# A change to a kernel

A Trainium2 kernel in raw Bass. Each change is traced through the code before it is run; then its result is given, and at the end why.

## The inputs

From the reference program:

~~~python
D_MODEL = 1024
BATCH = 1
SEQ = 1024
DEPTH = 1
ATT_HEAD_DIM = 64
D_ATT = D_MODEL // 2
N_ATT_HEADS = D_ATT // ATT_HEAD_DIM
D_CONV = D_MODEL // 2
N_CONV_GROUPS = 8
CONV_WIDTH = 31
Q_BLOCK = 128
LN_EPS = 1e-5
GATE_INIT_STD = 0.02
DEEPNORM_ALPHA = (2 * DEPTH) ** 0.25
DEEPNORM_BETA = (8 * DEPTH) ** -0.25
IN_WIDTHS = (D_ATT, D_ATT, D_ATT, D_ATT, D_CONV, D_CONV, D_CONV, D_MODEL, D_MODEL)
D_IN = sum(IN_WIDTHS)
_first_inputs = first_inputs
_narrow_inputs = first_inputs
DEPTH_2 = 2
NORM_EPS = 1e-5
N_EVEN = (DEPTH_2 + 1) // 2
N_ODD = DEPTH_2 // 2
POOL_WINDOWS = (2, 4, 8, 16)
N_POOL_GROUPS = len(POOL_WINDOWS)
POOL_WIDTH = D_MODEL
POOL_GC = POOL_WIDTH // N_POOL_GROUPS
CONV_WIDTH_2 = D_MODEL
CONV_K = 3
EVEN_WIDTH = POOL_WIDTH + CONV_WIDTH_2
EVEN_IN = POOL_WIDTH + 3 * CONV_WIDTH_2 + EVEN_WIDTH
HEAD_DIM = 64
N_HEADS = D_MODEL // HEAD_DIM
N_KV_HEADS = 2
GROUP = N_HEADS // N_KV_HEADS
ATTN_WIDTH = N_HEADS * HEAD_DIM
WINDOW = 128
CHUNK = 64
def setup_inputs(seed=0):
    out = dict(first_inputs(seed))
    for name, value in second_inputs(seed + 1).items():
        if name != "x":
            out[name + "_2"] = value
    for name, value in third_inputs(seed + 2).items():
        if name != "x":
            out[name + "_3"] = value
    return out
def setup_inputs(seed=0):
    import zlib
    import numpy as np
    out = dict(_drawn_inputs(seed))
    spreads = {}
    factors = {'b_out_odd_2': 8.0, 'conv_b_3': 2.735, 'ple_norm_w_3': 4.041}
    for name, (base, spread) in spreads.items():
        noise = np.random.default_rng([zlib.crc32(name.encode()), seed]).standard_normal(out[name].shape)
        drawn = base * np.exp(spread * noise) if base else spread * noise
        out[name] = __import__('jax').numpy.asarray(drawn.astype(out[name].dtype))
    for name, factor in factors.items():
        out[name] = (out[name] * factor).astype(out[name].dtype)
    return out
~~~

## The kernel

This version passes the check below. Parts that the changes do not touch are left out, as marked.

~~~python
from contextlib import ExitStack
import numpy as np
import concourse.bass as bass
from concourse import mybir
from concourse.alu_op_type import AluOpType as ALU
F32 = mybir.dt.float32
FR = mybir.dt.float32r
I32 = mybir.dt.int32
ACT = mybir.ActivationFunctionType
M, A_, SUB, MAX, MIN = ALU.mult, ALU.add, ALU.subtract, ALU.max, ALU.min
KB = 256
S = 1024
# ... lines 13 to 55 left out
    def bank(self, *key):
        return self.bank_of[key] if self.live else self.bank_of.get(key, 0)
class Post:
    def __init__(self, book, e, engine):
        self.book, self.e, self.engine = book, e, engine
        self.count, self.seen, self.latest = {}, {}, None
    def up(self, name, *ix, also=(), by=1):
        sem = SEM_OF.get(name, name)
        n = self.count[sem] = self.count.get(sem, 0) + by
        self.latest = (sem, n)
        for key in ((name,) + ix, *also):
            if self.book.live:
                assert self.book.at[key] == (sem, n), key
            else:
                assert not self.book.checked or key not in self.book.at, key
                self.book.at[key] = (sem, n)
        return self.book.sem(sem, self.engine), by
# ... lines 73 to 78 left out
        self.book.at[(label, self.engine)] = self.latest
    def wait_ge(self, *key):
        if not self.book.live:
            return
        name, n = self.book.at[key]
        if self.seen.get(name, 0) < n:
            self.seen[name] = n
            self.e.wait_ge(self.book.sems[name], n)
    def own(self):
        name, n = self.latest
        if self.book.live and self.seen.get(name, 0) < n:
            self.seen[name] = n
            self.e.wait_ge(self.book.sems[name], n)
# ... lines 92 to 98 left out
        bank = self.ids[self.n % len(self.ids)]
        self.n += 1
        before = [event for b in range(bank, bank + self.width) for event in self.free.get(b, ())]
# ... lines 102 to 106 left out
        self.book, self.start, self.next, self.use, self.done = book, start, 0, 0, 0
# ... lines 108 to 146 left out
def shape_constants():
# ... lines 148 to 153 left out
    put("ident", p == i)
# ... lines 155 to 158 left out
    for m in range(128):
# ... lines 160 to 162 left out
        elif d < 16:
# ... lines 164 to 175 left out
def build(nc, ap, out):
    ctx = ExitStack()
    with ctx:
# ... lines 179 to 182 left out
        psum = ctx.enter_context(nc.psum_tensor("psum", [128, 8, 512], F32))
# ... lines 184 to 188 left out
        book = Book(lambda name: ctx.enter_context(nc.semaphore(name)))
        def view(at, *shape):
# ... lines 191 to 197 left out
            elif len(shape) == 3:
# ... lines 199 to 204 left out
        C_AT = 104.5
        cols = view(C_AT, NCOLS)
        ident = view(C_AT + 1.5, 128)
# ... lines 208 to 216 left out
        def row_in(name):
            a, k = ROW_AT[name]
            return ap["rows"][0:1, a:a + k].broadcast_to([128, k])
# ... lines 220 to 247 left out
        def weave(*gens):
            alive = [True] * len(gens)
            while any(a and g[2] for a, g in zip(alive, gens)):
                for k, (g, n, _) in enumerate(gens):
# ... lines 252 to 269 left out
        KA, KSW, V2, COS, SIN = view(72, S), view(76, S), view(80, 8, 128), view(84, S), view(88, S)
# ... lines 271 to 275 left out
        PRU, PTU = [view(84 + 4 * i, 4, 256) for i in range(3)], [view(96 + 4 * i, 2, 512) for i in range(2)]
        STU = [view(104 + i / 16, 12) for i in range(3)]
# ... lines 278 to 292 left out
        def places(at):
            here = [at]
            def get(*shape):
                n = 1
                for x in shape:
                    n *= x
                a = here[0]
                here[0] += n / 256
                return view(a, *shape)
            return get, here
        get, here = places(8.0625)
        PWr, PWi = get(32, 9), get(32, 9)
        Fr, Fi = get(7, 32), get(7, 32)
        Are, Aim, DT5, ARG, NR, NI, RCP, T1s, T2s, EC, ES = [get(32) for _ in range(11)]
        Bre, Bim, Cre, Cim, Bbr, Bbi = [get(4, 16) for _ in range(6)]
        Gr, Gi = get(4, 128), get(4, 128)
        Xa, Xb = get(4, 144), get(4, 144)
        CAr, CAi = get(4, 9, 16), get(4, 9, 16)
        kk_at = here[0]
        KK = get(8, 128)
# ... lines 313 to 319 stand in the diff
        DTt, ACS, ETOT = view(PH_AT + 1.5, 8, 16), view(PH_AT + 2.0, 8, 16), view(PH_AT + 2.5, 8, 16)
        AA, DEC = view(PH_AT + 3.0, 8, 16), view(PH_AT + 3.5, 8, 16)
        get, here = places(40)
        RAW3 = [get(515), get(515)]
        BTs, CTs = [get(S), get(S)], [get(S), get(S)]
        XD3, BM3, XDD3 = [get(256), get(256)], [get(128), get(128)], [get(256), get(256)]
        DD3, EX3 = [get(4, 128), get(4, 128)], [get(4, 128), get(4, 128)]
        ST3 = get(256)
        SG3 = [get(512) for _ in range(3)]
        assert here[0] <= 80.0625, here[0]
# ... lines 330 to 345 left out
        def b32(x, n):
            return x.rearrange("p (a u) -> p a u", u=1).broadcast_to([128, 32, n])
        def lanes_of(e_, x):
            return x[:, 4 * e_:4 * e_ + 4].rearrange("p (a b) -> p a b", b=1).broadcast_to([128, 4, 16])
        def up4(x, n):
            return x.rearrange("p a (u c) -> p a u c", u=1).broadcast_to([128, 4, n, 16])
        def pw4(e_, x, lo, hi, rev=False):
# ... lines 353 to 355 left out
            return v.rearrange("p a (b u) -> p a b u", u=1).broadcast_to([128, 4, hi - lo, 16])
# ... lines 357 to 360 left out
        def m1_args(e_):
            return (g4(Gr), g4(Gi), pw4(e_, PWr, 0, 8, True), pw4(e_, PWi, 0, 8, True), up4(Bbr, 8), up4(Bbi, 8),
                    x4(Xa, 8), x4(Xb, 8))
        def ca_args(e_):
            return (CAr, CAi, pw4(e_, PWr, 0, 9), pw4(e_, PWi, 0, 9), up4(Cre, 9), up4(Cim, 9), x4(Xa, 9), x4(Xb, 9))
# ... lines 366 to 383 left out
        def tensor_program(e, w):
# ... lines 385 to 387 left out
            def take(ring, key, *freed):
                bank, before = ring.turn(*freed)
                book.bank_of[key] = bank
                for event in before:
                    w.wait_ge(*event)
                return bank
# ... lines 394 to 402 left out
            def tp(o, in_):
                n = in_.shape[0]
                return e.transpose(o, in_, ident[0:n, 0:n])
            def proj_cm(name, pre, src, c0, nblk, ring, freed, x=None, fine=False, base=0):
                for m in range(base, base + nblk):
                    at = c0 + 128 * (m - base)
                    u, hl = load_w(src[0:1024, at:at + 128], 8, 128)
                    for half in range(2):
                        key = (name,) + pre + (m, half)
                        bank = take(ring, key, *freed(m, half))
# ... lines 413 to 425 left out
            def proj_tm(name, pre, src, c0, n, ring, freed, x=None, tiles=range(8), ready=None):
# ... lines 427 to 429 left out
                for tile in tiles:
                    key = (name,) + pre + (tile,)
                    bank = take(ring, key, *freed(tile))
# ... lines 433 to 450 left out
            def proj_th(name, pre, src, c0, half, freed, x=None):
                tiles = range(4 * half, 4 * half + 4)
                banks = [0] * 4
                for p in range(4):
# ... lines 455 to 457 left out
                    for j, tile in enumerate(tiles):
                        key = (name,) + pre + (tile,)
                        if p == 0:
                            banks[j] = take(pb, key, *freed(tile))
# ... lines 462 to 474 left out
            def proj_first(blocks, x, turn, at):
                us = [load_w(src, 8, 128) for _, src, _ in blocks]
                for n in range(8):
# ... lines 478 to 482 left out
                    bank = take(pb, key, *blocks[i][2](half))
# ... lines 484 to 492 left out
            def proj_small(name, pre, r0, nblk, src, freed, ready):
                for m in range(0, nblk, 2):
                    r = book.raw_of.get((name,) + pre + (m,), 0)
                    wt = raw(r, 4, 256)
                    for b in range(2):
                        for half in range(2):
                            key = (name,) + pre + (m + b, half)
                            bank = take(pb, key, *freed(m + b, half))
# ... lines 501 to 508 left out
            def turn_half(stage, gap_tiles, hf):
                for kb in range(8):
                    key = ("turn", stage, kb, hf)
                    bank = take(pb, key, ("x", stage, kb, hf))
# ... lines 513 to 533 left out
            def scores(k):
# ... lines 535 to 539 left out
                for c, to in keys_of(k):
                    banks = [take(sbk[h], ("sc", k, h, c), ("att_p", k, h, c)) for h in range(2)]
# ... lines 542 to 547 left out
                    if last:
                        for h in range(2):
                            e.matmul(psum[:, banks[h], to - c - 128:to - c], ident, mneg, start=False, stop=True).then_inc(
                                *w.up("sc", k, h, c))
            def turned(k, h):
                for c, to in keys_of(k):
                    bank = take(tbk, ("att_tp", k, h, c), ("att_t", k, h, c))
# ... lines 555 to 558 left out
            def values(k):
                hp, qb = PAIRS[k]
                bank = take(obk, ("att_o", k), ("att_z", k))
# ... lines 562 to 582 left out
            def ln():
                for half in range(2):
                    bank = take(qkb, ("ln_mean", half), ("ln_sub", half, 3))
# ... lines 586 to 590 left out
                for half in range(2):
                    bank = take(qkb, ("ln_var", half), ("ln_rs", half))
# ... lines 593 to 599 left out
                for half in range(2):
                    bank = take(qkb, ("ln_row", half), ("ln_out", half, 3))
                    w.wait_ge("ln_rc", half)
                    for j in range(4):
                        r = LRS[half][:, j:j + 1].broadcast_to([128, 128])
                        t = e.matmul(psum[:, bank, tile_of(j)], r, ident, start=True, stop=True)
# ... lines 606 to 621 left out
            w2 = ap["w_in_even_2"]
            xs = view(24, 4, S)
            turn_half("ev", xs, 0)
            proj_first([(("z2_ps", 8 + m - m % 2, m % 2), w2[:, 5120 + 128 * m:5248 + 128 * m],
# ... lines 626 to 643 stand in the diff
                    for k in range(4):
                        for i, (b, a) in enumerate(((Bbr, CAr), (Bbi, CAi))):
                            for hf in range(2):
                                lo = slice(64 * hf, 64 * hf + 64)
# ... lines 648 to 662 left out
            for g in range(4):
                run(proj_cm("u2_ps", (g,), w2, 256 * g, 2, pb, lambda m, half: [("u2", g, m, half)]))
                run(proj_cm("z2_ps", (2 * g,), w2, 4096 + 256 * g, 2, pb, lambda m, half: [("z2", 2 * g, m, half)]))
                for m in range(2):
                    for half in range(2):
                        bank = take(pb, ("pool_ps", g, m, half), ("pool", g, m, half))
# ... lines 669 to 683 left out
            def rope_mm(key, x, half, waits, banks):
                bank = take(banks, ("rope_ps",) + key, ("rope_t",) + key)
# ... lines 686 to 697 left out
            for half in range(2):
                bank = take(pb, ("swap_ps", half), ("ksw", half))
# ... lines 700 to 708 left out
            def z_tile(i, half, ring):
                u, hl = late[i]
                bank = take(ring, ("z2o_ps", 4 + i, half), ("z2o", 4 + i, half))
# ... lines 712 to 718 left out
            sbk, tb2, ob2, b7 = Banks(free_bank, [0, 1, 2, 3]), Banks(free_bank, [4, 5]), Banks(free_bank, [6]), Banks(free_bank, [7])
            def scores2(u):
                n, g, hq = UNITS[u]
                k0 = blocks_of(u)[1]
                kbase = 128 * n - 128 + k0
                banks = [take(sbk, ("s2", u, p), ("s2_in", u, p)) for p in range(2)]
# ... lines 725 to 727 left out
                for k in range(2):
                    for p in range(2):
                        kt, ko = (KA, KSW)[(g + p) % 2], 64 * p
                        t = e.matmul(psum[:, banks[p], 256 * k + k0:256 * k + 256],
# ... lines 732 to 735 left out
            def turned2(u):
                for kb in blocks_of(u)[0]:
                    bank = take(tb2, ("t2", u, kb), ("t2_out", u, kb))
                    w.wait_ge("p2_nrm", u)
                    for p in range(2):
                        for k in range(2):
                            t = tp(psum[:, bank, tile_of(2 * p + k)], PRU[u % 3][:, 2 * k + p, 128 * kb:128 * kb + 128])
                    t.then_inc(*w.up("t2", u, kb))
# ... lines 744 to 756 stand in the diff
                if u < 32:
                    scores2(u)
                if 2 <= u < 34:
# ... lines 760 to 776 left out
            gb, rb, ob, sb, xb = [Banks(free_bank, [k]) for k in (3, 4, 5, 6, 7)]
            w3 = ap["w_in_3"]
            def dt_gen():
                for half, _ in enumerate(proj_cm("dt_ps", (), w3, 5008, 1, pbk, lambda _, half: [("dt_c", half)], x="b3")):
                    bank = take(pbk, ("dt_tp", half), ("dt_add", half))
# ... lines 782 to 787 left out
                bank = take(pbk, ("dt_acs",), ("dt_dec_in",), ("dt_et",))
# ... lines 789 to 793 left out
            def prep(g):
                for i, (cb, _) in enumerate(prep_blocks(g)):
                    yield from proj_cm("cv_ps", (g, i), w3, 3072 + 128 * cb, 1, pbk,
                                       lambda _, half: [("cv_raw", g, i, half)])
            def front(g, c):
                BT, CT, cs = BTs[g % 2], CTs[g % 2], tile_of(c)
                bank = take(gb, ("gp", g, c), ("ch_m", g, c))
# ... lines 801 to 803 left out
                bank = take(rb, ("rowp", g, c), ("ch_ex", g, c), ("ch_dd", g, c))
                w.wait_ge("dt_aa")
                for hh in range(4):
                    t = e.matmul(psum[:, bank, tile_of(hh)], AA[:, c, 4 * g + hh:4 * g + hh + 1].broadcast_to([128, 128]),
                                 tri, start=True, stop=True)
                t.then_inc(*w.up("rowp", g, c))
                bank = take(xb, ("xt", g, c), ("ch_xd", g, c), ("ch_bm", g, c))
# ... lines 811 to 814 left out
            def back(g, c):
                n = c % 2
                bank = take(sb, ("st", g, c), ("ch_st", g, c))
# ... lines 818 to 820 left out
                bank = take(ob, ("yo", g, c), ("ch_y", g, c))
# ... lines 822 to 841 left out
            def gate(g):
                yield from proj_cm("zg_ps", (g,), w3, 2048 + 256 * g, 2, pbk, lambda m, half: [("zg", g, m, half)])
                for half in range(2):
                    bank = take(pbk, ("y_ms", g, half), ("y_v", g, half))
# ... lines 846 to 855 left out
            def uproj(e_):
                run(proj_cm("u_ps", (e_,), w3, 128 * e_, 1, pbk, lambda _, half: [("ycm", e_, half)]))
                for hf in range(2):
                    bank = take(ubk, ("ut", e_, hf), ("uc", e_, hf))
# ... lines 860 to 864 left out
                for hf in range(2):
                    bank = take(ubk, ("ug_t", e_, hf), ("ug", e_, hf))
# ... lines 867 to 873 left out
            def mid(e_):
                m1 = tab5(e_)[0]
                for k in range(2):
                    bank = take(wbk, ("w5_ps", e_, k), ("w5", e_, k))
# ... lines 878 to 885 left out
            def back5(e_):
                _, (car, cai, _, _), TG = tab5(e_)
                for hf in range(2):
                    lo = 64 * hf
                    bank = take(ybk, ("y5_ps", e_, hf), ("ys", e_, hf))
# ... lines 891 to 900 left out
                for hf in range(2):
                    bank = take(ubk, ("yt_t", e_, hf), ("yt", e_, hf))
# ... lines 903 to 924 left out
            for ch in range(2):
                r = book.raw_of.get(("ple", ch), 0)
# ... lines 927 to 939 left out
        def scalar_program(e, w):
# ... lines 941 to 1058 left out
            e.dma_start(ident, cst_in("ident")).then_inc(*w.landed("fix", 1))
# ... lines 1060 to 1252 left out
            def s5_tables():
# ... lines 1254 to 1257 left out
                e.dma_start(DH[0:16, :], ap["s5_D_3"]).then_inc(*w.landed("tb_d"))
# ... lines 1259 to 1264 left out
                w.wait_ge("sc_cos", "s5")
                e.activation(EC, EC, ACT.Sin).then_inc(*w.up("cos", "s5"))
                w.wait_ge("sc_sin", "s5")
                e.activation(ES, ARG, ACT.Sin).then_inc(*w.up("sin", "s5"))
# ... lines 1269 to 1276 stand in the diff
                            w.wait_ge("tb_kst", e_ - 1)
                        else:
# ... lines 1279 to 1285 stand in the diff
                        w.wait_ge("tb_mst", e_)
                        e.activation(KK[0:16, hf:8:2, :],
                                     psum[0:16, book.bank("tb_k", e_, hf), :].rearrange("p (a b) -> p a b", a=4),
                                     ACT.Copy).then_inc(*w.up("tb_kk", e_, hf))
# ... lines 1290 to 1302 left out
            for name in ("tb_kst", 7), ("tb_z", 7), ("tb_cast", 7), ("tb_mst", 7), ("tb_est", 7):
# ... lines 1304 to 1329 left out
            for k, (dst, src) in enumerate(((rot, cst_in("rot")), (band, cst_in("band")), (vb2, row_in("v2")),
# ... lines 1331 to 1342 left out
            def od_turn():
# ... lines 1344 to 1346 left out
                e.dma_start(POSI, ap["positions_2"].broadcast_to([128, S])).then_inc(*w.landed("posi"))
# ... lines 1348 to 1368 left out
            def powers(u):
                st, pr, k0 = STU[u % 3], PRU[u % 3], blocks_of(u)[1]
                w.wait_ge("p2_mx", u)
                for i in range(4):
                    e.activation(pr[:, i, k0:256], pr[:, i, k0:256], ACT.Exp, bias=st[:, i:i + 1],
# ... lines 1374 to 1376 left out
            def turned2(u):
                for kb in blocks_of(u)[0]:
                    w.wait_ge("t2", u, kb)
                    if u >= 2:
                        w.wait_ge("o2", u - 2)
# ... lines 1382 to 1388 left out
            def tick(u):
# ... lines 1390 to 1393 left out
                if u >= 8 and u % 4 == 0:
                    n = u // 4 - 2
                    w.wait_ge("zo2", u - 5)
# ... lines 1397 to 1422 left out
            def od_post(hf):
                w.wait_ge("o2", 31)
# ... lines 1425 to 1529 left out
            def s5_go():
# ... lines 1531 to 1536 left out
                w.wait_ge("tb_est", 7)
# ... lines 1538 to 1654 left out
        def vector_program(e, w):
# ... lines 1656 to 1680 left out
            def split_half(stage, src, half, kbs):
                for kb in kbs:
                    if kb % 4 != 1:
                        w.wait_ge("x_hi", stage, kb, half)
                        e.tensor_tensor(XL[:, kb, half_of(half)], src(kb)[:, half_of(half)],
                                        XH[:, kb, half_of(half)].bitcast(F32), SUB).then_inc(
# ... lines 1687 to 1707 left out
            def turn_half(stage, hf, gcol):
                for kb in range(8):
                    sl = half_of(hf)
                    w.wait_ge("x_hi", stage, kb, hf)
                    e.scalar_tensor_tensor(XL[:, kb, sl], ps_of("turn", stage, kb, hf), gcol(kb), XH[:, kb, sl].bitcast(F32),
                                           M, SUB).then_inc(*w.up("x_lo_v", stage, kb, hf, also=[("x", stage, kb, hf)]))
            def split_x(stage, src):
                for kb in range(8):
                    if kb % 4 != 1:
                        w.wait_ge("x_hi", stage, kb)
                        e.tensor_tensor(XL[:, kb, :], src(kb), XH[:, kb, :].bitcast(F32), SUB).then_inc(
# ... lines 1719 to 1724 left out
            def norm_to_x(stage, H, gcol, scr_at, eps, x_free):
                xs = view(scr_at + 8, 4, S)
                for hf in range(2):
# ... lines 1728 to 1735 left out
                    for kb in range(8):
                        sl = half_of(hf)
                        w.wait_ge("x_hi", stage, kb, hf)
                        e.scalar_tensor_tensor(XL[:, kb, sl], ps_of("turn", stage, kb, hf), gcol(kb),
                                               XH[:, kb, sl].bitcast(F32), M, SUB).then_inc(
                                                   *w.up("x_lo_v", stage, kb, hf, also=[("x", stage, kb, hf)]))
            for half in range(2):
                for kb in range(1, 8, 2):
                    w.wait_ge("x_hi", "b1", kb, half)
                    sl = half_of(half)
                    e.tensor_tensor(XL[:, kb, sl], XSTAGE[:, kb, sl], XH[:, kb, sl].bitcast(F32), SUB).then_inc(
# ... lines 1747 to 1793 left out
            def sums(k, h):
# ... lines 1795 to 1799 left out
                e.tensor_tensor_scan(q[:, ::-1], q[:, ::-1], zero.broadcast_to([128, nk]), 1.0, M, A_).then_inc(
# ... lines 1801 to 1891 left out
            def ln_half(hf):
                for j in range(7):
# ... lines 1894 to 1904 left out
                    if 1 <= j < 5:
# ... lines 1906 to 1909 left out
                        e.scalar_tensor_tensor(hx, hx, mv[:, 0:1], G1, SUB, M).then_inc(*w.up("o1_n", tile - 1))
# ... lines 1911 to 1935 left out
            def sincos(tag, ang, cs, tmp):
# ... lines 1937 to 1942 left out
                e.tensor_scalar(tmp, tmp, MAGIC, None, SUB).then_inc(*w.up("sc_turns", tag, 1))
                for k, c in enumerate((C1, C2, C3)):
# ... lines 1945 to 1956 left out
            def tt(o, a, b, op, *key, also=()):
                e.tensor_tensor(o, a, b, op).then_inc(*w.up("tbv", *key, also=also))
            def cmul(key, o, a, b, ta, tb):
                w.own()
                tt(ta, a[1], b[1], M, *key, 0)
                tt(o[0], a[0], b[0], M, *key, 1)
                tt(tb, a[1], b[0], M, *key, 2)
                tt(o[1], a[0], b[1], M, *key, 3)
                w.own()
                tt(o[0], o[0], ta, SUB, *key, 4)
                tt(o[1], o[1], tb, A_, *key, 5)
            def cmul_shared(key, name, args):
                or_, oi, ar, ai, br, bi, ta, tb = args
                w.own()
                tt(or_, ar, br, M, *key, 1)
                tt(oi, ar, bi, M, *key, 3)
                w.own()
                w.wait_ge(name, *key[1:])
                tt(or_, or_, ta, SUB, *key, 4)
                tt(oi, oi, tb, A_, *key, 5)
            def s5_tables():
                w.wait_ge("turn", "ev", 7, 1)
                e.memset(KK[0:16, :, :], 0.0).then_inc(*w.up("tbv", "kz", also=[("tb_kz",)]))
# ... lines 1980 to 1982 left out
                tt(T1s, Are, DT5, M, "t1", also=[("tb_t1",)])
                tt(ARG, Aim, DT5, M, "arg")
# ... lines 1985 to 1991 left out
                tt(PWr[:, :, 1], NR, EC, M, "pw1", 0)
                tt(PWi[:, :, 1], NR, ES, M, "pw1", 1)
                yield
                xa, xb = (x.rearrange("p a b -> p (a b)")[:, 0:128].rearrange("p (a b) -> p a b", a=32) for x in (Xa, Xb))
                for k in (1, 2, 4):
                    cmul(("pw", k), (PWr[:, :, k + 1:2 * k + 1], PWi[:, :, k + 1:2 * k + 1]),
                         (PWr[:, :, 1:k + 1], PWi[:, :, 1:k + 1]), (b32(PWr[:, :, k], k), b32(PWi[:, :, k], k)),
                         xa[:, :, 0:k], xb[:, :, 0:k])
                yield
                sr, si = EC, ES
                for k, (a, b) in enumerate([(T1s, T2s), (EC, ES)] + [(Fr[:, q, :], Fi[:, q, :]) for q in range(7)]):
                    w.own()
                    tt(a, sr, sr, M, "sq", k, 0)
                    tt(NI, si, si, M, "sq", k, 1)
                    e.scalar_tensor_tensor(b, sr, 2.0, si, M, M).then_inc(*w.up("tbv", "sq", k, 2))
                    w.own()
                    tt(a, a, NI, SUB, "sq", k, 3)
# ... lines 2009 to 2011 left out
                e.tensor_scalar(ARG, PWr[:, :, 1], 1.0, None, SUB).then_inc(*w.up("tbv", "zoh"))
                tt(T1s, Are, Are, M, "zoh", 0)
                tt(T2s, Aim, Aim, M, "zoh", 1)
                w.own()
                tt(T1s, T1s, T2s, A_, "zoh", 2)
# ... lines 2017 to 2019 left out
                for out_, a, b, op, k in ((NR, (ARG, Are), (PWi[:, :, 1], Aim), A_, 4),
                                          (NI, (PWi[:, :, 1], Are), (ARG, Aim), SUB, 8)):
                    w.own()
                    tt(T1s, a[0], a[1], M, "zoh", k)
                    tt(T2s, b[0], b[1], M, "zoh", k + 1)
                    w.own()
                    tt(out_, T1s, T2s, op, "zoh", k + 2)
                w.own()
# ... lines 2028 to 2042 stand in the diff
                        w.wait_ge("tb_cast", e_ - 1)
# ... lines 2044 to 2064 stand in the diff
                        w.wait_ge("hc_ps", j, m, half)
                        w.wait_ge("gc2", j, m, half)
                        w.wait_ge("cu_pad", 1)
                        e.tensor_tensor(CU[:, m, 2 + 512 * half:514 + 512 * half], ps_of("hc_ps", j, m, half),
# ... lines 2069 to 2099 left out
            for g, win in enumerate(WINS):
                run(proj_cm(2))
                for m in range(2):
# ... lines 2103 to 2114 left out
                    e.scalar_tensor_tensor(PL[:, m, :], src[:, 16:16 + S], 1.0 / win, U2[:, m, 16:16 + S], M, SUB).then_inc(
# ... lines 2116 to 2122 left out
                    e.tensor_tensor(PL[:, m, 0:k], src[:, 16:16 + k], U2[:, m, 16:16 + k], SUB).then_inc(
# ... lines 2124 to 2135 left out
            def o2(kh, ch, tile):
# ... lines 2137 to 2142 left out
            for kh, half in ((0, 0), (0, 1), (1, 0), (1, 1)):
                for ch in range(2):
                    for tile in range(4 * half, 4 * half + 4):
                        o2(kh, ch, tile)
# ... lines 2147 to 2173 left out
            def v2_ev(tile):
                w.wait_ge("v2_ps", tile)
                w.wait_ge("od_cst")
                e.tensor_tensor(V2[:, tile, :], psum[:, book.bank("v2_ps", tile), 0:128], vb2, A_).then_inc(
# ... lines 2178 to 2186 left out
            def weigh(u):
                _, g, hq = UNITS[u]
                st, pr, k0 = STU[u % 3], PRU[u % 3], blocks_of(u)[1]
# ... lines 2190 to 2195 left out
                for p in range(2):
                    w.wait_ge("s2", u, p)
                    for k in range(2):
                        i = 2 * k + p
                        e.tensor_tensor_reduce(
                            pr[:, i, k0:256], psum[:, book.bank("s2", u, p), 256 * k + k0:256 * k + 256], band[:, k0:256], 1.0,
# ... lines 2202 to 2209 left out
            def divide(u):
                st, pr, k0 = STU[u % 3], PRU[u % 3], blocks_of(u)[1]
# ... lines 2212 to 2217 left out
                for i in range(4):
                    e.tensor_scalar(pr[:, i, k0:256], pr[:, i, k0:256], den[:, i:i + 1], None, M).then_inc(
                        *w.up("p2_n", u, i, also=[("p2_nrm", u)] if i == 3 else []))
            def gated2(u):
                n, g, hq = UNITS[u]
                z = Z2[:, 4 * g + 2 * hq:4 * g + 2 * hq + 2, tile_of(n)]
# ... lines 2224 to 2238 stand in the diff
                w.wait_ge("h2_in", tile)
                e.tensor_tensor(o, o, ps_of("o3_ps", ch, tile), A_).then_inc(*w.up("o3", ch, tile))
            def fill():
# ... lines 2242 to 2283 left out
            def dt_gen():
                def dt_ev(_, half):
                    w.wait_ge("dt_tp", half)
                    w.wait_ge("ssd_cst")
                    e.tensor_tensor(DTt[:, 4 * half:4 * half + 4, :],
                                    ps_of("dt_tp", half).rearrange("p (a b) -> p a b", a=4)[:, :, 112:128],
                                    dtb.rearrange("p (u h) -> p u h", u=1).broadcast_to([128, 4, 16]), A_).then_inc(
# ... lines 2291 to 2296 left out
                e.scalar_tensor_tensor(AA, DTt, -1.0, alog.rearrange("p (u h) -> p u h", u=1).broadcast_to([128, 8, 16]),
# ... lines 2298 to 2305 left out
            def prep(g):
                for i, (cb, dst) in enumerate(prep_blocks(g)):
# ... lines 2308 to 2327 left out
            def over4(x, n):
                return x.rearrange("p (a u) -> p a u", u=1).broadcast_to([128, 4, n])
            def front(g, c):
# ... lines 2331 to 2336 left out
                for hh in range(4):
                    e.scalar_tensor_tensor(DD3[n][:, hh, :], rowp[:, hh, :], ACS[:, c, 4 * g + hh:4 * g + hh + 1], sneg,
                                           SUB, A_).then_inc(*w.up("ch_f", g, c, hh, also=[("ch_dd", g, c)] if hh == 3 else []))
# ... lines 2340 to 2348 left out
                e.tensor_tensor(EX3[n], EX3[n], CTs[g % 2][:, cs].rearrange("p (u b) -> p u b", u=1).broadcast_to(
# ... lines 2350 to 2352 left out
                e.tensor_tensor(DD3[n], DD3[n], psum[:, book.bank("gp", g, c), 0:128].rearrange(
                    "p (u b) -> p u b", u=1).broadcast_to([128, 4, 128]), M).then_inc(
# ... lines 2355 to 2424 left out
            def mid(e_):
# ... lines 2426 to 2438 left out
                e.tensor_tensor(Gi5, Gi5, Xb5, SUB).then_inc(*op(3))
                w.own()
                for k, (src, dst) in enumerate(((Gr5, Wr5), (Gi5, Wi5))):
                    for j in range(4):
                        e.tensor_tensor_scan(dst[:, j, :], R8[:, 4 * e_ + j:4 * e_ + j + 1].broadcast_to([128, 128]),
# ... lines 2444 to 2453 left out
                e.tensor_tensor(Hr5[:, :, o], Hr5[:, :, o], Xa5[:, :, n], SUB).then_inc(*op(6))
# ... lines 2455 to 2521 left out
        def gpsimd_program(e, w):
            def start_w(u):
# ... lines 2524 to 2526 left out
                e.tensor_tensor(lo, raw(book.raw_of.get(("w", u), 0), kbs, n), hi.bitcast(F32), SUB).then_inc(
# ... lines 2528 to 2559 left out
            def split_half(stage, src, half, kbs):
                for kb in kbs:
                    w.wait_ge("x_hi", stage, kb, half)
                    e.tensor_tensor(XL[:, kb, half_of(half)], src(kb)[:, half_of(half)], XH[:, kb, half_of(half)].bitcast(F32),
                                    SUB).then_inc(*w.up("x_lo_p", stage, kb, half, also=[("x", stage, kb, half)]))
            def split_x(stage, src):
                for kb in (1, 5):
                    w.wait_ge("x_hi", stage, kb)
                    e.tensor_tensor(XL[:, kb, :], src(kb), XH[:, kb, :].bitcast(F32), SUB).then_inc(
                        *w.up("x_lo_p", stage, kb, also=[("x", stage, kb, 0), ("x", stage, kb, 1)]))
            ws.pump(2)
            for half in range(2):
                for kb in range(0, 8, 2):
                    w.wait_ge("x_hi", "b1", kb, half)
                    sl = half_of(half)
                    e.tensor_tensor(XL[:, kb, sl], XSTAGE[:, kb, sl], XH[:, kb, sl].bitcast(F32), SUB).then_inc(
# ... lines 2576 to 2589 left out
            def tt(o, a, b, op, *key, also=()):
                e.tensor_tensor(o, a, b, op).then_inc(*w.up("tbp", *key, also=also))
            def shared(key, name, args):
                _, _, _, ai, br, bi, ta, tb = args
                tt(ta, ai, bi, M, *key, 0)
                tt(tb, ai, br, M, *key, 1, also=[(name,) + key[1:]])
            def s5_tables():
                for _ in range(5):
                    yield
                for e_ in range(8):
                    w.wait_ge("tbv", "bb", e_, 5)
                    if e_:
                        w.wait_ge("tb_k0", e_ - 1)
                    shared(("m1", e_), "tb_m1p", m1_args(e_))
                    yield
                    w.wait_ge("tbv", "m1", e_, 5)
# ... lines 2606 to 2631 stand in the diff
            weave((proj_cm(28), 1, True), (s5_tables(), 1, True))
            run(proj_cm(16))
            for half in range(2):
                split_half("ev0", lambda kb: OUT[:, 8 + kb, :], half, (1, 5))
# ... lines 2636 to 2646 left out
            def tick(u):
                if u >= 8 and u % 4 == 0:
                    n = u // 4 - 2
                    w.wait_ge("x_hi", "odo", n)
                    e.tensor_tensor(XL[:, :, tile_of(n)], Z2[:, :, tile_of(n)], XH[:, :, tile_of(n)].bitcast(F32), SUB).then_inc(
# ... lines 2652 to 2719 left out
        def sync_program(e, w):
# ... lines 2721 to 2787 left out
            def store_k(e_):
                w.wait_ge("tb_k0", e_)
                e.dma_start(k_dram[e_][:, :, 112:240], KK[0:16, :, :]).then_inc(*w.landed("tb_kst", e_))
            def s5_tables():
                w.wait_ge("turn", "ev", 7, 1)
                load_bc(0)
                w.wait_ge("tb_kz")
                for e_ in range(8):
                    e.dma_start(k_dram[e_][:, :, 0:112], KK[0:16, :, 0:112]).then_inc(*w.landed("tb_z", e_))
# ... lines 2797 to 2805 stand in the diff
                        load_bc(e_ + 1)
                    w.wait_ge("tb_ca", e_)
                    for k, x in enumerate((CAr, CAi)):
# ... lines 2809 to 2813 left out
                        w.wait_ge("tb_m1", e_, k)
                    e.dma_start(t_dram[e_][:, 0:1024].rearrange("p (a b) -> p a b", a=16), M1B).then_inc(
                        *w.landed("tb_mst", e_))
# ... lines 2817 to 2823 stand in the diff
                store_k(7)
            weave((proj_cm(28), 1, True), (s5_tables(), 1, True))
            run(proj_cm(16))
# ... lines 2827 to 2880 left out
            for name in ("y_st", 3), ("tb_kst", 7), ("tb_z", 7), ("tb_cast", 7), ("tb_mst", 7), ("tb_est", 7):
# ... lines 2882 to 2885 left out
            for e_ in range(8):
                if e_ < 7:
                    run(proj_cm(1))
                for half, _ in enumerate(proj_cm(1)):
# ... lines 2890 to 2918 left out
        for book.checked in (False, True):
# ... lines 2920 to 2922 left out
        book.live = True
# ... lines 2924 to 2987 left out
~~~

## The check

Each version is built for the chip and then run in the instruction-level simulator with its race detector on. The run must end, and the outputs must be finite and agree with the reference within bounds. A version can fail by a data race, a semaphore race, a deadlock, NaN or inf, wrong values, a read of memory that it has not written, or a refusal by the build. The simulator fills memory that was never written with NaN and refuses most reads of bytes that still belong to an earlier tile.

## Change 1, to the kernel above

~~~diff
--- before.py
+++ after.py
@@ -313,7 +313,8 @@
         M1 = [view(kk_at, 8, 64), view(kk_at + 2, 8, 64)]
         M1B = view(kk_at, 16, 64)
         DH = get(64)
-        assert here[0] <= 32.5, here[0]
+        GEr, GEi, XEa, XEb = get(4, 128), get(4, 128), get(4, 64), get(4, 64)
+        assert here[0] <= 40, here[0]
         Y3 = view(8, 8, S)
         tri, sneg = view(PH_AT, 128), view(PH_AT + 0.5, 128)
         dtb, alog = view(PH_AT + 1.0, 16), view(PH_AT + 1.0 + 1 / 16, 16)
@@ -626,18 +627,17 @@
                          lambda half, m=m: [("z2", 8 + m - m % 2, m % 2, half)]) for m in range(4)],
                        "ev", lambda: turn_half("ev", xs, 1), 4)
             def s5_tables():
-                for _ in range(6):
+                for _ in range(5):
                     yield
                 for e_ in range(8):
-                    yield
-                    yield
+                    for _ in range(3):
+                        yield
                     for k, src in enumerate((Gr, Gi)):
                         bank = take(pb, ("tb_tp", e_, k), ("tb_m1", e_, k))
                         w.wait_ge("tbv", "m1", e_, 5)
                         for j in range(4):
                             t = tp(psum[:, bank, tile_of(j)], src[:, j, :])
                         t.then_inc(*w.up("tb_tp", e_, k))
-                    yield
                     yield
                     banks = [take(pb, ("tb_k", e_, hf), ("tb_kk", e_, hf)) for hf in range(2)]
                     w.wait_ge("tb_ca", e_)
@@ -744,13 +744,16 @@
             def values2(u):
                 n, g, hq = UNITS[u]
                 kbs = blocks_of(u)[0]
-                bank = take(ob2, ("o2", u), ("zo2", u))
+                if u >= 2:
+                    w.wait_ge("zo2", u - 2)
+                elif u == 0:
+                    take(ob2, ("o2",), ("zo2", 31))
                 for kb in kbs:
                     w.wait_ge("t2_out", u, kb)
                 w.wait_ge("v2", 7)
                 for kb in kbs:
                     for p in range(2):
-                        t = e.matmul(psum[64 * p:64 * p + 64, bank, 0:256], V2[:, n - 1 + kb, 64 * g:64 * g + 64],
+                        t = e.matmul(psum[64 * p:64 * p + 64, 6, 256 * (u % 2):256 * (u % 2) + 256], V2[:, n - 1 + kb, 64 * g:64 * g + 64],
                                      PTU[u % 2][:, kb, 256 * p:256 * p + 256], start=kb == kbs[0], stop=kb == 1)
                 t.then_inc(*w.up("o2", u))
             def tick(u):
@@ -1269,8 +1272,8 @@
                 for _ in range(5):
                     yield
                 for e_ in range(8):
-                    yield
-                    yield
+                    for _ in range(3):
+                        yield
                     for k in range(2):
                         w.wait_ge("tb_tp", e_, k)
                         if e_:
@@ -1279,7 +1282,6 @@
                             w.wait_ge("tb_z", 7)
                         e.activation(M1[k], ps_of("tb_tp", e_, k).rearrange("p (a b) -> p a b", a=8), ACT.Copy).then_inc(
                             *w.up("tb_m1", e_, k))
-                    yield
                     yield
                     for hf in range(2):
                         w.wait_ge("tb_k", e_, hf)
@@ -2028,15 +2030,26 @@
                 tt(NR, NR, RCP, M, "zoh", 12)
                 tt(NI, NI, RCP, M, "zoh", 13)
                 yield
+                def direct(e_):
+                    idb = ident[0:16, 0:16].rearrange("p (u b) -> p u b", u=1).broadcast_to([16, 8, 16])
+                    dd = DH[0:16, 8 * e_:8 * e_ + 8].rearrange("p (a u) -> p a u", u=1).broadcast_to([16, 8, 16])
+                    x0 = Xa.rearrange("p a b -> p (a b)")[0:16, 0:128].rearrange("p (a b) -> p a b", a=8)
+                    w.wait_ge("tb_d")
+                    tt(x0, idb, dd, M, "x0", e_)
+                    for hf in range(2):
+                        w.wait_ge("tb_kk", e_, hf)
+                    w.own()
+                    tt(KK[0:16, :, 0:16], KK[0:16, :, 0:16], x0, A_, "k0", e_, also=[("tb_k0", e_)])
                 for e_ in range(8):
+                    if e_:
+                        direct(e_ - 1)
                     w.wait_ge("tb_bc", e_)
                     if e_:
-                        w.wait_ge("tb_e", e_ - 1)
                         w.wait_ge("tb_k", e_ - 1, 1)
                     cmul(("bb", e_), (Bbr, Bbi), (lanes_of(e_, NR), lanes_of(e_, NI)), (Bre, Bim), Xa[:, :, 0:16],
                          Xb[:, :, 0:16])
                     if e_:
-                        w.wait_ge("tb_est", e_ - 1)
+                        w.wait_ge("tb_tp", e_ - 1, 1)
                     cmul_shared(("m1", e_), "tb_m1p", m1_args(e_))
                     yield
                     if e_:
@@ -2044,21 +2057,9 @@
                     cmul_shared(("ca", e_), "tb_cap", ca_args(e_))
                     w.own()
                     e.tensor_scalar(CAi, CAi, -1.0, None, M).then_inc(*w.up("tbv", "cai", e_, also=[("tb_ca", e_)]))
-                    yield
-                    yield
-                    yield
-                    yield
-                    idb = ident[0:16, 0:16].rearrange("p (u b) -> p u b", u=1).broadcast_to([16, 8, 16])
-                    dd = DH[0:16, 8 * e_:8 * e_ + 8].rearrange("p (a u) -> p a u", u=1).broadcast_to([16, 8, 16])
-                    x0 = Xa.rearrange("p a b -> p (a b)")[0:16, 0:128].rearrange("p (a b) -> p a b", a=8)
-                    w.wait_ge("tb_d")
-                    w.wait_ge("tb_e", e_)
-                    tt(x0, idb, dd, M, "x0", e_)
-                    for hf in range(2):
-                        w.wait_ge("tb_kk", e_, hf)
-                    w.own()
-                    tt(KK[0:16, :, 0:16], KK[0:16, :, 0:16], x0, A_, "k0", e_, also=[("tb_k0", e_)])
-                    yield
+                    for _ in range(5):
+                        yield
+                direct(7)
             def conv_part():
                 for j in range(4):
                     def hc_ev(m, half):
@@ -2224,15 +2225,15 @@
                 w.wait_ge("o2", u)
                 for k in range(2):
                     w.wait_ge("z2o", 4 * g + 2 * hq + k, n // 4)
-                e.tensor_tensor(z, z, psum[:, book.bank("o2", u), 0:256].rearrange("p (a b) -> p a b", a=2), M).then_inc(
+                e.tensor_tensor(z, z, psum[:, 6, 256 * (u % 2):256 * (u % 2) + 256].rearrange("p (a b) -> p a b", a=2), M).then_inc(
                     *w.up("zo2", u))
             def tick(u):
+                if 4 <= u < 36:
+                    gated2(u - 4)
                 if u < 32:
                     weigh(u)
                 if 1 <= u < 33:
                     divide(u - 1)
-                if 4 <= u < 36:
-                    gated2(u - 4)
             def o3(ch, tile):
                 o = H2(tile)[:, ch, :]
                 w.wait_ge("o3_ps", ch, tile)
@@ -2606,26 +2607,26 @@
                     w.wait_ge("tb_bc", e_)
                     shared(("ca", e_), "tb_cap", ca_args(e_))
                     yield
-                    yield
-                    w.wait_ge("tb_tp", e_, 1)
-                    w.wait_ge("tb_ca", e_)
+                    if e_:
+                        w.wait_ge("tb_est", e_ - 1)
                     f = [[x[:, q, 4 * e_:4 * e_ + 4].rearrange("p (a b) -> p a b", b=1).broadcast_to([128, 4, 1 << q])
                           for x in (Fr, Fi)] for q in range(7)]
-                    e.memset(Gr[:, :, 0:1], 1.0).then_inc(*w.up("tbp", "e1", e_, 0))
-                    e.memset(Gi[:, :, 0:1], 0.0).then_inc(*w.up("tbp", "e1", e_, 1))
-                    e.tensor_copy(Gr[:, :, 1:2], f[0][0]).then_inc(*w.up("tbp", "e1", e_, 2))
-                    e.tensor_copy(Gi[:, :, 1:2], f[0][1]).then_inc(*w.up("tbp", "e1", e_, 3))
+                    e.memset(GEr[:, :, 0:1], 1.0).then_inc(*w.up("tbp", "e1", e_, 0))
+                    e.memset(GEi[:, :, 0:1], 0.0).then_inc(*w.up("tbp", "e1", e_, 1))
+                    e.tensor_copy(GEr[:, :, 1:2], f[0][0]).then_inc(*w.up("tbp", "e1", e_, 2))
+                    e.tensor_copy(GEi[:, :, 1:2], f[0][1]).then_inc(*w.up("tbp", "e1", e_, 3))
                     for q in range(1, 7):
                         k = 1 << q
-                        (fr, fi), xa, xb = f[q], Xa[:, :, 0:k], Xb[:, :, 0:k]
+                        (fr, fi), xa, xb = f[q], XEa[:, :, 0:k], XEb[:, :, 0:k]
                         w.own()
-                        tt(xa, Gi[:, :, 0:k], fi, M, "e", e_, q, 0)
-                        tt(Gr[:, :, k:2 * k], Gr[:, :, 0:k], fr, M, "e", e_, q, 1)
-                        tt(xb, Gi[:, :, 0:k], fr, M, "e", e_, q, 2)
-                        tt(Gi[:, :, k:2 * k], Gr[:, :, 0:k], fi, M, "e", e_, q, 3)
+                        tt(xa, GEi[:, :, 0:k], fi, M, "e", e_, q, 0)
+                        tt(GEr[:, :, k:2 * k], GEr[:, :, 0:k], fr, M, "e", e_, q, 1)
+                        tt(xb, GEi[:, :, 0:k], fr, M, "e", e_, q, 2)
+                        tt(GEi[:, :, k:2 * k], GEr[:, :, 0:k], fi, M, "e", e_, q, 3)
                         w.own()
-                        tt(Gr[:, :, k:2 * k], Gr[:, :, k:2 * k], xa, SUB, "e", e_, q, 4)
-                        tt(Gi[:, :, k:2 * k], Gi[:, :, k:2 * k], xb, A_, "e", e_, q, 5, also=[("tb_e", e_)] if q == 6 else [])
+                        tt(GEr[:, :, k:2 * k], GEr[:, :, k:2 * k], xa, SUB, "e", e_, q, 4)
+                        tt(GEi[:, :, k:2 * k], GEi[:, :, k:2 * k], xb, A_, "e", e_, q, 5, also=[("tb_e", e_)] if q == 6 else [])
+                    yield
                     yield
                     yield
                     yield
@@ -2797,9 +2798,9 @@
                 for _ in range(5):
                     yield
                 for e_ in range(8):
+                    yield
                     if e_:
                         store_k(e_ - 1)
-                    yield
                     yield
                     if e_ < 7:
                         w.wait_ge("tbv", "ca", e_, 5)
@@ -2817,7 +2818,7 @@
                     yield
                     yield
                     w.wait_ge("tb_e", e_)
-                    for k, x in enumerate((Gr, Gi)):
+                    for k, x in enumerate((GEr, GEi)):
                         e.dma_start(t_dram[e_][:, 2048 + 512 * k:2560 + 512 * k].rearrange("p (a b) -> p a b", a=4),
                                     x).then_inc(*w.landed("tb_est", *((e_,) if k else (e_, 0))))
                     yield
~~~

### Trace

1. Hunks in order.
- Layout: `M1`, `M1B` and `DH` stay. `GEr, GEi` (4x128) and `XEa, XEb` (4x64) are appended, and the cap goes from 32.5 to 40.
- Tensor `s5_tables`: 5 lead yields, then 3 before `tb_tp` and 1 before `tb_k`.
- `values2`: fixed bank 6, column half `256 * (u % 2)`, wait on `("zo2", u - 2)`, one `take` at `u == 0`.
- Scalar `s5_tables`: 3+1 yields instead of 2+2.
- Vector `s5_tables`: `direct(e_ - 1)` opens trip `e_`, and `direct(7)` follows the loop. Waits on `tb_e` go, and `tb_est` becomes `tb_tp`.
- Vector `gated2`: same half of bank 6, moved to the head of `tick`.
- Gpsimd: the E table is built in `GEr/GEi/XEa/XEb`, one step earlier. It waits on `tb_est` of `e_ - 1`, no longer on `tb_tp` or `tb_ca`.
- Sync: `store_k` moves one yield later, and the E stores read `GEr, GEi`.

2. Space, in fp32 elements from 8.0625 KiB: 576 (PW) + 448 (F) + 352 (eleven of 32) + 384 (B) + 1024 (G) + 1152 (X) + 1152 (CA) + 1024 (KK) + 64 (DH) = 6176 = 24.125 KiB. The old end is 32.1875. The new buffers add 1024 + 512 = 1536 = 6 KiB, giving an end of 38.1875, which is 39104 bytes against 40960. The assert holds.

3. Who else owns 32.1875 to 38.1875? `xs = view(24, 4, S)` covers 24 to 40. Tensor reads it up to `turn ev 7 1`. Vector waits for that before any `tbv`, and gpsimd waits `("tbv", "bb", 0, 5)` before its first memset, so `xs` is closed by that chain. The views of `CU`, `U2` and `PL` are left out, so an overlap there can be neither shown nor excluded. `Y3` also spans 8 to 40 but belongs to a later phase, and both scalar and sync wait `("tb_est", 7)`.

4. Is E legal without the `tb_tp` and `tb_ca` waits? It no longer touches `Gr`, `Gi`, `Xa` or `Xb`. Its inputs `Fr, Fi` precede `bb`. At q=1, k=2: columns 0:2 are read after `w.own()`, and the four e1 writes precede that. At q=6, k=64: `XEa` is exactly 64 wide and columns 64:128 are written. Trip e=1 overwrites `GEr` after `("tb_est", 0)`, the key posted with the second store and therefore with the full count. Sync reads after `tb_e`. All operands are SBUF, which gpsimd may access.

5. Is `Gr` free for `m1(e)`? Its only remaining printed reader is the transpose pair, and `w.wait_ge("tb_tp", e_ - 1, 1)` covers both k on the in-order tensor count. `Bbr` is guarded by `tb_k` of `e_ - 1`, and `CAr` by that plus `tb_cast`.

6. Is `Xa` shared safely? `direct(0)` in trip 1 writes `x0` into `Xa`. Its last readers, the ca ops of trip 0, finished at the `w.own()` before `cai`. The `k0` op reads `x0` after `w.own()`. `cmul` for bb(1) opens with `w.own()`, so `k0` is complete before `Xa` is rewritten. Gpsimd waits bb(1,5) before writing `Xa`. `direct(7)` has no later sharer in the loop.

7. `KK` and `M1` alias at `kk_at`. `M1` of trip 1 waits `tb_kst` 0, the store waits `tb_k0` 0, and `k0` waits both `tb_kk` halves. The KK activation waits `tb_mst`. The chain M1, mst, kk, k0, kst, next M1 has no gap.

8. Does the new order form a cycle? Relative steps for trip e, with 6 steps per trip: vector bb/m1/(direct of e-1) at 5, gpsimd ca at 6, gpsimd E at 7, tensor tp at 8, scalar M1 and tensor K at 9, scalar KK at 10. `direct(e)` comes at 11, after KK at 10. E(e) at 7 needs the store of e-1, whose own wait is `tb_e` of e-1. Sync `store_k(e-1)` at 6 needs vector step 5. No cycle appears in the printed lines. Gpsimd totals 1+1+4 = 6 yields and vector 1+5 = 6, so the rates match.

9. PSUM in `values2`. At u=0 `take` collects the earlier releases of bank 6 and registers `("zo2", 31)`. Bytes are safe: u=2 rewrites half 0 after `("zo2", 0)`. Do the accumulate flags survive? `start=kb == kbs[0]` clears the bits of the whole bank per written quadrant. o2(u-1) is already complete in tensor order, and a clear leaves its data. Partitions 0-63 and 64-127 are separate quadrants, so the groups for p=0 and p=1 do not disturb each other.

10. Is there a bank conflict? o2(u) writes bank 6 on all four quadrants while `gated2(u-1)` reads bank 6 on all four. The Trainium skill's PSUM page says that TensorE and VectorE on one bank and quadrant at once collide even at disjoint columns, so ordering is needed per bank. The old code had it: a single-bank ring made o2(u) wait `zo2(u-1)`. The new code waits only `zo2(u-2)`, and u=1 waits on no `zo2` at all.

11. Could another wait supply that order? For o2(1): `("t2_out", 1, kb)` rests on t2(1), on `p2_nrm` 1, which is vector tick 2. `v2` 7 is unrelated. `gated2(0)` runs at vector tick 4. Of the work ahead on the tensor queue, `scores2(4)` needs the release from weigh(2), at vector tick 2, and `turned2` 2 needs `p2_nrm` 2, from vector tick 3. Neither lies behind `gated2(0)`. Only if values2(1) sat behind the turn of unit 3 would `p2_nrm` 3, posted at vector tick 4 after the moved `gated2(0)`, order it. The tensor `tick` line that places `values2` is left out. Its own printed waits do not give the order.

12. A middle trip, u=10: o2(10) waits `zo2` 8, and `gated2(9)` runs at vector tick 13. `p2_nrm` 10 comes at tick 11. The gap is the same. At u=31, `gated2(30)` is at tick 34 and o2(31) waits only `zo2` 29. After the loop the registered `zo2` 31 protects reuse.

13. Weighing. The table part closes by `tb_est`, `tb_tp` and the `own` waits, leaving only the unseen neighbours above 32.5. Bank 6 is the exposed place: a PE write beside a DVE read of the other half, with no direct wait. It holds only if the unseen tick placement puts `values2` far enough behind. The forecast is a data race in the form of a PSUM bank conflict, with real doubt over that hidden line.

Verdict before the run: it fails with a data race (chance of passing: 42 in 100).

### Result

The version failed with a data race.

~~~text
PsumBankConflict: PSUM bank conflict (core 0): PE WRITE(psum) and the earlier DVE READ(psum) both use PSUM bank 6, partitions 0-31, and nothing orders them: the earlier instruction is DVE instruction #1097 and engine PE is only synchronized with DVE instructions through #1096.
Prior Instruction I-20926 : DVE TensorTensor wait:S[b2_evac]>=67 out=[dt.float32@arena_set+10240:[[28544, 128], [1024, 2], [1, 128]]] in=[dt.float32@arena_set+10240:[[28544, 128], [1024, 2], [1, 128]], dt.float32@psum_set+3072:[[4096, 128], [1, 256]]] op=AluOpType.mult  update:S[p2_dve]++1
Current Instruction I-8785 :  PE Matmult wait:S[t2_ca]>=2 out=[dt.float32@psum_set+3328:[[4096, 64], [1, 256]]] in=[dt.float32@arena_set+26112:[[28544, 128], [1, 256]], dt.float32@arena_set+20480:[[28544, 128], [1, 64]]] start_tensor_calc=True stop_tensor_calc=True tile_size=(128, 64) tile_position=(0, 0) 
~~~

## Trying a fix

Steps 10 and 11 found this. `psum_set+3072`, read by DVE #1097, is `gated2(0)` on half 0. `psum_set+3328`, written by PE with `t2_ca` at 2, is `values2(1)` on half 1. PE knows DVE only through #1096. The wait must name `zo2` of `u - 1`.

~~~diff
--- before.py
+++ after.py
@@ -745,7 +745,7 @@
                 n, g, hq = UNITS[u]
                 kbs = blocks_of(u)[0]
-                if u >= 2:
-                    w.wait_ge("zo2", u - 2)
-                elif u == 0:
+                if u:
+                    w.wait_ge("zo2", u - 1)
+                else:
                     take(ob2, ("o2",), ("zo2", 31))
                 for kb in kbs:
~~~

Every unit after the first now waits for the preceding `gated2`, so no write to bank 6 meets a read of its other half. The vector count is in order, so the wait also covers `u - 2`. The halves, the early `gated2` and the table changes stay. `gated2(u - 1)` needs only `o2` of `u - 1`, already issued by tensor, so no printed cycle arises. Hidden waits on `z2o` and later views above 32.1875 KiB remain a modest risk. Chance of passing: 87 in 100.

The patched version passed the check.

The run confirms that ordering each write after the previous unit's read clears the conflict; no chip ran it. This cures the fault and gives up the overlap of `o2(u)` with `gated2(u - 1)`. The halves now add no overlap.

"The wait must name `zo2` of `u - 1`" is too strong: a wait on `p2_nrm` 3 would also order unit 1. "needs only `o2`" is false: `gated2` also waits for `z2o`, and on the vector queue `gated2(u - 1)` stands behind `weigh(u + 2)`, which waits for the scores of unit `u + 2`. That no cycle arises rests on the left-out lines of the tensor `tick`; the passing run shows no deadlock.

## Why change 1 failed

The deciding rule is on the Trainium skill's PSUM page: TensorE writing and VectorE reading one bank and quadrant together collide, even in disjoint columns. Before the change, the one-bank ring behind `take(ob2, ("o2", u), ("zo2", u))` gave that order.

A chip would be exposed too. The page reports `PSUM_COLLISION`, status 1004 and mostly wrong data for the reader when the accesses overlap. Whether these two overlap in time is not run.

The trace in hindsight. Step 10 decided it, asking for order per bank rather than per half. Step 11 carried it, and step 12 showed the same gap in a middle trip. All three hold.

Recounted: 6176 elements, end 32.1875 KiB, then 1536 more, end 38.1875 KiB or 39104 bytes. The tick numbers in step 12 also hold.

Step 11 left the placement of `values2` in the tensor `tick` open, and the failing run settles that it does not stand behind the turn of unit 3. Step 3 left the neighbours above 32.1875 KiB open. The patched version keeps that layout and passed, so the check finds no fault there.

To carry over. When a change splits one PSUM bank into halves so that a TensorE write and a VectorE read may alternate, check that the waits, directly or through other waits, order each write after the previous unit's read of the same bank and quadrants, including the first unit that skips the reuse wait.
